# A change to a kernel

A Trainium2 kernel in Tile. Each change is traced through the code before it is run; then its result is given, and at the end why.

## The inputs

From the reference program:

~~~python
D_MODEL = 2048
BATCH = 1
SEQ = 1024
DEPTH = 1
GMLP_CHUNK = 128
GMLP_GROUPS = 4
GMLP_GROUP_DIM = 128
GMLP_WIDTH = GMLP_GROUPS * GMLP_GROUP_DIM
DN_HEADS = 8
DN_HEAD_DIM = 128
DN_WIDTH = DN_HEADS * DN_HEAD_DIM
DN_CONV = 4
DN_CHUNK = 64
XA_HEADS = 4
XA_HEAD_DIM = 128
XA_WIDTH = XA_HEADS * XA_HEAD_DIM
N_MEM = 256
MIX_WIDTH = GMLP_WIDTH + DN_WIDTH + XA_WIDTH
EPS = 1e-6
SEG_WIDTHS = (GMLP_WIDTH, GMLP_WIDTH, GMLP_WIDTH,
              DN_WIDTH, DN_WIDTH, DN_WIDTH, DN_WIDTH, DN_HEADS, DN_HEADS,
              XA_WIDTH, XA_WIDTH)
IN_WIDTH = sum(SEG_WIDTHS)
SPLIT_POINTS = tuple(sum(SEG_WIDTHS[:i + 1]) for i in range(len(SEG_WIDTHS) - 1))
kernel_name = "hybrid_gmlp_gated_deltanet_memxattn_block"
_drawn_inputs = setup_inputs
def setup_inputs(seed: int = 0) -> dict:
    key = jax.random.key(seed)
    ks = jax.random.split(key, 16)
    f32 = jnp.float32
    nrm = lambda k_, shp: jax.random.normal(k_, shp, f32)
    x = nrm(ks[0], (BATCH, SEQ, D_MODEL))
    mem = nrm(ks[1], (BATCH, N_MEM, D_MODEL))
    ln_g = 1.0 + 0.1 * nrm(ks[2], (DEPTH, D_MODEL))
    w_in = nrm(ks[3], (DEPTH, D_MODEL, IN_WIDTH)) * D_MODEL ** -0.5
    gmlp_ln_g = 1.0 + 0.1 * nrm(ks[4], (DEPTH, GMLP_WIDTH))
    gmlp_ln_b = 0.1 * nrm(ks[5], (DEPTH, GMLP_WIDTH))
    gmlp_ws = nrm(ks[6], (DEPTH, GMLP_GROUPS, GMLP_CHUNK, GMLP_CHUNK)) * GMLP_CHUNK ** -0.5
    gmlp_bs = 1.0 + 0.1 * nrm(ks[7], (DEPTH, GMLP_GROUPS, GMLP_CHUNK))
    conv_w = nrm(ks[8], (DEPTH, DN_CONV, 3 * DN_WIDTH)) * DN_CONV ** -0.5
    dn_a_log = jnp.log(jax.random.uniform(ks[9], (DEPTH, DN_HEADS), f32, minval=1.0, maxval=16.0))
    dt = jnp.exp(jax.random.uniform(ks[10], (DEPTH, DN_HEADS), f32,
                                    minval=math.log(1e-3), maxval=math.log(1e-1)))
    dn_dt_bias = dt + jnp.log(-jnp.expm1(-dt))
    dn_norm_g = 1.0 + 0.1 * nrm(ks[11], (DEPTH, DN_HEAD_DIM))
    mem_norm_g = 1.0 + 0.1 * nrm(ks[12], (DEPTH, D_MODEL))
    w_mem_kv = nrm(ks[13], (DEPTH, D_MODEL, 2 * XA_WIDTH)) * D_MODEL ** -0.5
    w_out = nrm(ks[14], (DEPTH, MIX_WIDTH, D_MODEL)) * MIX_WIDTH ** -0.5
    final_g = 1.0 + 0.1 * nrm(ks[15], (D_MODEL,))
    return {"x": x, "mem": mem, "ln_g": ln_g, "w_in": w_in,
            "gmlp_ln_g": gmlp_ln_g, "gmlp_ln_b": gmlp_ln_b, "gmlp_ws": gmlp_ws, "gmlp_bs": gmlp_bs,
            "conv_w": conv_w, "dn_a_log": dn_a_log, "dn_dt_bias": dn_dt_bias, "dn_norm_g": dn_norm_g,
            "mem_norm_g": mem_norm_g, "w_mem_kv": w_mem_kv, "w_out": w_out, "final_g": final_g}
def setup_inputs(seed=0):
    import zlib
    import numpy as np
    out = dict(_drawn_inputs(seed))
    spreads = {}
    factors = {'gmlp_ln_g': 4.471,
     'gmlp_ln_b': 4.129,
     'gmlp_bs': 3.209,
     'mem_norm_g': 8.0,
     'dn_norm_g': 3.029}
    for name, (base, spread) in spreads.items():
        noise = np.random.default_rng([zlib.crc32(name.encode()), seed]).standard_normal(out[name].shape)
        drawn = base * np.exp(spread * noise) if base else spread * noise
        out[name] = __import__('jax').numpy.asarray(drawn.astype(out[name].dtype))
    for name, factor in factors.items():
        out[name] = (out[name] * factor).astype(out[name].dtype)
    return out
~~~

## The kernel

This version passes the check below. Parts that the changes do not touch are left out, as marked.

~~~python
import heapq
import math
from contextlib import ExitStack, contextmanager
import concourse.bass as bass
import concourse.tile as tile
from concourse import mybir
from concourse._compat import with_exitstack
F32 = mybir.dt.float32
F32R = mybir.dt.float32r
AF = mybir.ActivationFunctionType
ALU = mybir.AluOpType
AX = mybir.AxisListType
PSUM = bass.MemoryType.PSUM
DRAM = bass.MemoryType.DRAM
P = 128
# ... lines 16 to 19 left out
HT = 512
NT = HT // P
NMEM = 256
GW, DW, XW = 512, 1024, 512
NG, NH, NX = 4, 8, 4
# ... lines 25 to 37 left out
class Op:
    __slots__ = ("eng", "fn", "args", "kw", "cls", "idx", "cost", "lat", "nbytes", "lock", "n", "succ", "ready", "at",
                 "tab", "lead", "tail")
class Engine:
    def __init__(self, plan, eng, ns):
        self.plan, self.eng, self.ns = plan, eng, ns
    def __getattr__(self, name):
        fn = getattr(self.ns, name)
# ... lines 46 to 56 stand in the diff
        self.seen = {}
        self.heir = {}
        self.users = {}
        self.cls = 5.0
        self.gate = None
        self.bundle = None
# ... lines 63 to 68 left out
    def rank(self, cls):
        old, self.cls = self.cls, cls
        yield
        self.cls = old
# ... lines 73 to 78 left out
    def together(self):
        self.bundle = []
        yield
        self.bundle = None
    def region(self, ap):
        name = ap.tensor.name
        step = list(ap.ap)
# ... lines 86 to 101 left out
        at = {0}
# ... lines 103 to 110 left out
    def add(self, eng, name, fn, args, kw):
        o = Op()
        o.eng, o.fn, o.args, o.kw, o.cls, o.idx = eng, fn, args, kw, self.cls, len(self.ops)
# ... lines 114 to 123 left out
        if self.gate is not None:
            deps.add(self.gate)
        for write, aps in ((False, ins), (True, outs)):
            for ap in aps:
# ... lines 128 to 130 left out
                for e in log:
                    q0, q1, m, w, op = e
                    if p0 < q1 and q0 < p1 and mask & m:
                        if (write or w) and op is not o:
# ... lines 135 to 145 left out
        if eng == "pe" and self.bundle is not None:
# ... lines 147 to 150 left out
        for d in deps:
            if d.lead is not o.lead and o.lead not in d.succ:
# ... lines 153 to 156 left out
    def price(self, o, name, outs, ins):
        out = outs[0]
        n = math.prod(out.shape[1:])
        both = [*outs, *ins]
        psum = any(i.space == PSUM for i in both)
        pointer = any(i.shape[-1] == 1 and math.prod(i.shape[1:]) == 1 for i in ins[1:])
        o.nbytes = o.lock = o.tab = 0
        o.lat = 0.0
        if name == "dma_start":
# ... lines 166 to 179 stand in the diff
            o.cost = (165.0 if psum else 200.0) + 0.82 * n + (105.0 if pointer else 0.0)
            o.cost += 100.0 if "accum_out" in o.kw else 0.0
        elif o.eng == "dve":
            n = max([n] + [math.prod(i.shape[1:]) for i in ins])
            o.cost = (n + 151) / 0.96 + (60.0 if pointer and name == "scalar_tensor_tensor" else 0.0)
            if name == "tensor_scalar" and not psum:
                o.cost = 150.0 + 0.65 * n
            o.lock = not psum and (name.startswith("tensor_") or name == "scalar_tensor_tensor")
            o.lock = o.lock and name != "tensor_reduce"
        else:
            o.lock = 1
            if name in ("memset", "affine_select"):
                o.cost = (100.0 if name == "memset" else 200.0) + 0.83 * n * (1 if name == "memset" else 1.4)
                o.lat = 800.0 if name == "affine_select" else 0.0
            else:
                o.cost = 750.0 + 200.0 * (n - 1) if n < 8 else 200.0 + 2.1 * n
    def run(self, ap):
        n = 1
        for s, k in reversed(list(ap.ap)[ap.space != DRAM :]):
            if k > 1 and s != n:
                break
            n *= k
        return n
    def issue(self):
# ... lines 204 to 208 left out
        for o in self.ops:
            if o.n == 0 and o.lead is o:
                heapq.heappush(soon[o.eng], (0.0, o.idx))
        left = len(self.ops)
        while left:
            best = None
            for e in free:
                if now[e]:
                    t = free[e]
                elif soon[e]:
# ... lines 219 to 221 left out
                if best is None or t < best[0]:
                    best = (t, e)
            t, e = best
            while soon[e] and soon[e][0][0] <= t:
                i = heapq.heappop(soon[e])[1]
                heapq.heappush(now[e], (self.ops[i].cls, i))
            head = self.ops[heapq.heappop(now[e])[1]]
            for o in (head, *head.tail):
# ... lines 230 to 234 left out
                end = t + o.cost
                if o.lock:
                    held[e] = end
                free[e] = end - min(self.OVERLAP[e], 0.5 * o.cost)
                done = end + o.lat
                if o.nbytes:
# ... lines 241 to 279 left out
):
# ... lines 281 to 284 left out
    ps = ctx.enter_context(tc.tile_pool(name="ps", bufs=1, space=PSUM))
    dr = ctx.enter_context(tc.tile_pool(name="dr", bufs=1, space=DRAM))
    R = Plan(nc)
    V, S, G, PE, Q = R.dve, R.act, R.pool, R.pe, R.sp
    rank, behind = R.rank, R.behind
    def C(shape, name, dt=F32):
        return sb.tile(list(shape), dt, name=name, tag=name)[:]
    def DT(shape, name, dt=F32):
        return dr.tile(list(shape), dt, name=name, tag=name)[:]
    class Ring:
        def __init__(self, tag, n, shape, pool=sb, dt=F32):
            self.bufs = [pool.tile(list(shape), dt, name=f"{tag}{i}", tag=f"{tag}{i}")[:] for i in range(n)]
# ... lines 297 to 315 left out
        R.users[t.tensor.name] = []
        R.heir[t.tensor.name] = old.tensor.name
# ... lines 318 to 328 left out
        R.users[t.tensor.name] = []
# ... lines 330 to 336 left out
    ring = {t: Slots(t, 2, [P, HT]) for t in ("kT", "qT", "vs", "kd", "ai")}
# ... lines 338 to 347 left out
    dnr = Ring("dn", 4, [P, HT], pool=ps)
# ... lines 349 to 359 left out
    G.affine_select(out=ident, in_=ident, compare_op=ALU.not_equal, fill=1.0, base=0,
                    pattern=[[-1, P]], channel_multiplier=1)
# ... lines 362 to 373 left out
    def mm(a, lhs, rhs, start, stop, cls=9):
        with rank(cls):
            return PE.matmul(a, lhs, rhs, start=start, stop=stop, skip_group_check=True)
    def triple(a, l, r, start, stop, cls=9):
# ... lines 378 to 394 left out
    states, steps, tblk = C([P, NH * P], "states"), C([P, HT], "steps"), C([P, 2 * NT, 64], "tblk")
    R.users[states.tensor.name] = []
# ... lines 397 to 405 left out
        for sl in parts or kv_parts(k):
            Q.dma_start(kvraw[k % 4][:, sl], w_mem_kv[k * P : (k + 1) * P, sl])
    def load_x(tt, tag, after=(None,) * 4):
# ... lines 409 to 412 left out
    y1 = C([P, 2 * NT, 32], "y1")
    rows = y1.rearrange("p c m -> p (c m)")[:, 0:P]
# ... lines 415 to 442 left out
    def spread_mem(q, parts=(range(4),)):
        h, l = (ring[t](F32R).rearrange("p (k n) -> p k n", k=4) for t in ("gt", "inv"))
        for ks in parts:
            for mt in range(2):
# ... lines 447 to 449 left out
                sl, k4 = slice(mt * P, (mt + 1) * P), slice(ks[0], ks[-1] + 1)
# ... lines 451 to 482 left out
    for k in range(KT):
# ... lines 484 to 494 left out
        for h in range(NX):
            sl = slice(h * P, (h + 1) * P)
            triple(ka[h][:, :NMEM], (hi[:, sl], lo[:, sl]), (mh[:, kk], ml[:, kk]), k == 0, k == KT - 1)
        for mt in range(2):
            sl = slice(mt * P, (mt + 1) * P)
# ... lines 500 to 517 left out
        if k == 7:
# ... lines 519 to 522 left out
            PE.matmul(pt[:, 0:NMEM], ones, dg, start=True, stop=True)
            S.copy(rmb, pt[:, 0:NMEM])
# ... lines 525 to 530 left out
    kv_d = DT([2, NX, P, 2, NMEM], "kvd")
    with rank(1):
        kfs = [t[:, i * NMEM : (i + 1) * NMEM] for t in (ring["xr"](), ring["xr"]()) for i in range(2)]
        for h in range(NX):
            S.copy(kfs[h], ka[h][:, :NMEM])
    for h in range(NX):
        V.tensor_tensor(out=kfs[h], in0=kfs[h], in1=rmb, op=ALU.mult)
    for mt in range(2):
        t = [ring["ai"](F32R) for _ in range(2)]
        S.activation(t[0], va[mt], AF.Copy, scale=rm[mt])
        V.scalar_tensor_tensor(t[1], va[mt], rm[mt], t[0], op0=ALU.mult, op1=ALU.subtract)
# ... lines 542 to 552 left out
    R.gate = kvmark[-1]
    G.affine_select(out=utri, in_=ones, compare_op=ALU.is_ge, fill=0.0, base=0,
                    pattern=[[1, P]], channel_multiplier=-1)
    Q.dma_start(rows[0:96], conv_w.rearrange("k (c p) -> (k c) p", p=P))
    Q.dma_start(rows[96:100], gmlp_ln_g[0].rearrange("(c p) -> c p", p=P))
    Q.dma_start(rows[100:104], gmlp_ln_b[0].rearrange("(c p) -> c p", p=P))
    Q.dma_start(rows[104:105], dn_norm_g)
# ... lines 560 to 565 left out
    pt = dnr()
    PE.transpose(pt[:, 0:105], rows[0:105], ident[0:105, 0:105])
    cw = C([P, 96], "cw")
    col2 = C([P, 9], "col2")
    S.copy(cw, pt[:, 0:96])
    S.copy(col2, pt[:, 96:105])
# ... lines 572 to 574 left out
    R.users[abw.tensor.name] = []
    abv = abw.rearrange("p (k c) -> p k c", c=32)
    G.memset(abv[:, :, 16:32], 0.0)
    V.tensor_copy(abv[:, :, 0:16], abf)
    st = [states[:, h * P : (h + 1) * P] for h in range(NH)]
    R.gate = None
    NJ = NH // 2
# ... lines 582 to 588 stand in the diff
    gv_d = [DT([P, NG, HT], f"gvd{h}") for h in range(2)]
    mix2_d = [[DT([2, P, HT], f"mixd{h}_{k}") for k in range(KT // 2)] for h in range(2)]
    mix_d = [[t[i] for t in ts for i in range(2)] for ts in mix2_d]
    set1 = list(range(NG, NG + NH))
    set2 = list(range(NG)) + list(range(NG + NH, KT))
    hs_d = [DT([NH, P, HT], f"hsd{i}") for i in range(4)]
    s2_d = [[DT([2, P, HT], f"sd{j}_{i}") for i in range(4)] for j in range(NH // 2)]
    s_d = [[t[k] for t in ts] for ts in s2_d for k in range(2)]
    def over(bufs):
        r = Ring("", 0, None)
        r.bufs = bufs
        return r
# ... lines 601 to 605 left out
    def prep1(i):
        tt = NT + i
# ... lines 608 to 610 left out
        for q in range(2):
            a, b, c, d, e = (pieces() for _ in range(5))
# ... lines 613 to 617 left out
            with R.together():
                for u, pair in enumerate(((c, a), (d, b))):
                    for kk in range(4):
                        for n, t in enumerate(pair):
                            g = 2 * n + kk % 2
                            PE.matmul(abp[g * 32 : g * 32 + 32, i * P : (i + 1) * P], abv[:, 4 * q + NH * u + kk],
# ... lines 624 to 632 left out
        with rank(1):
            S.activation(y, y, AF.Silu)
    abts = [C([P, NT, 2 * NH], f"abt{hf}") for hf in range(2)]
    y2 = C([P, 2 * NT, 64], "y2")
    G.memset(y2, 0.0)
    r3, ww = ([steps[:, i * P : (i + 1) * P] for i in two] for two in ((0, 1), (2, 3)))
# ... lines 639 to 645 stand in the diff
        NU = NT * NH
        sc = scs[hf]
        beta, gg, gc, egl, edk, ngb = (sc[:, i] for i in range(6))
        w0, w1, w2, w3, w4, egc = (sc[:, i] for i in range(6, 12))
        abt = abts[hf]
        with rank(1):
            S.activation(beta, abt[:, :, NH:], AF.Tanh, scale=0.5)
            V.tensor_scalar(beta, beta, 1.0, 0.5, op0=ALU.add, op1=ALU.mult)
            V.tensor_tensor(out=w0, in0=abt[:, :, 0:NH], in1=rep(dtb, NT), op=ALU.add)
# ... lines 655 to 666 left out
            V.tensor_tensor(out=gg, in0=w0, in1=rep(nal, NT), op=ALU.mult)
            dp = dnab()
            ggf = gg.rearrange("p t h -> p (t h)")
            PE.matmul(dp[:, 0:NU], utri, ggf, start=True, stop=True)
            PE.matmul(dp[:, NU : 2 * NU], ones, ggf, start=True, stop=True)
            gcf = gc.rearrange("p t h -> p (t h)")
# ... lines 673 to 677 left out
            S.activation(egc, gc, AF.Exp)
            V.tensor_scalar(ngb, egc, -1.0, None, op0=ALU.mult)
            V.tensor_scalar(w0, gc, -1.0, None, op0=ALU.mult)
            tp = dnab()
            PE.transpose(tp[0:NU, 0:P], gcf, ident)
# ... lines 683 to 685 left out
            PE.transpose(tp[0:NU, 0:P], egc.rearrange("p t h -> p (t h)"), ident)
            V.tensor_copy(gr, tp[0:NU, 0:P])
            Q.dma_start(ecs[hf].rearrange("t h p -> (t h) p"), gr)
        for h in range(NH):
            e = tok(ring["E"]())
            Q.dma_start(e, gcs[hf][:, h].partition_broadcast(P))
            G.affine_select(out=e, in_=e, compare_op=ALU.is_ge, fill=NEG, base=0,
                            pattern=[[0, NT], [1, P]], channel_multiplier=-1)
            for tt in range(NT):
# ... lines 695 to 697 left out
    def to_tokens(*pairs):
        with R.together():
            for src, tp in pairs:
                for tt in range(NT):
                    PE.transpose(tp[:, tt * P : (tt + 1) * P], src[:, tt * P : (tt + 1) * P], ident)
        return [tok(tp) for src, tp in pairs]
    def conv(which, h, hf, o):
# ... lines 705 to 707 left out
        if hf == 0:
            G.memset(xr[:, 0:3], 0.0)
# ... lines 710 to 716 left out
    def by_token(o, src, scale):
        for tt in range(NT):
            S.activation(o[:, tt], src[:, tt], AF.Copy, scale=scale[:, tt : tt + 1])
    def sumsq(o, src):
        for tt in range(NT):
            S.activation(jk[:, 0:P], src[:, tt], AF.Square, accum_out=o[:, tt : tt + 1])
    def qk(h, hf, tiles, hs, gt, bank):
# ... lines 724 to 731 left out
        V.tensor_tensor(out=hs[:, 3], in0=hs[:, 2], in1=edk[:, :, h], op=ALU.mult)
# ... lines 733 to 741 left out
        V.tensor_tensor(out=hs[:, 4], in0=hs[:, 4], in1=hs[:, 1], op=ALU.mult)
        ch, cl = (ring["inv"](F32R).rearrange("p (t s c) -> p t s c", s=2, c=P) for _ in range(2))
        for i, src in enumerate((k, q)):
            split_to(ch[:, :, i], cl[:, :, i], tok(src), V)
        for t2 in range(NT // 2):
            d = bank
            for j in range(2):
                tt = 2 * t2 + j
                triple(d[:, j * 2 * P : (j + 1) * 2 * P], (ch[:, tt, 0], cl[:, tt, 0]), (ch[:, tt], cl[:, tt]),
                       True, True, R.cls)
            dv = d.rearrange("p (t s c) -> p t s c", s=2, c=P)
            ts = slice(2 * t2, 2 * t2 + 2)
            V.tensor_tensor(out=gt[:, ts], in0=dv[:, :, 0], in1=e[:, ts], op=ALU.mult)
            V.tensor_tensor(out=ai[:, ts], in0=dv[:, :, 1], in1=e[:, ts], op=ALU.mult)
        V.tensor_tensor(out=q, in0=q, in1=vs.rearrange("p t c -> p (t c)"), op=ALU.mult)
    def blocks_out(gt, n):
        gv = gt.rearrange("p h t i -> p (h t) i")
        gdr = [DT([8, 32, 32], f"gdr{n}_{b}") for b in range(4)]
        for b in range(4):
            sl = slice(b * 32, (b + 1) * 32)
            with rank(1):
                Q.dma_start(gdr[b].rearrange("c j i -> j c i"), gv[sl, :, sl])
# ... lines 764 to 778 stand in the diff
                            pattern=[[1, 32], [-1, 32]], channel_multiplier=0)
        with rank(cls):
            for j in range(31):
                n1, m = 31 - j, j + 1
                tv = tmp[:, 0 : n1 * m].rearrange("p (n m) -> p n m", m=m)
# ... lines 784 to 859 stand in the diff
        heads = []
        for i, h in enumerate(hp):
            kd, ai, vs = (t[:, tt] for t in rest[i])
            at = 2 * i if scan_banks[0] is scan_banks[1] else 0
            d = [scan_banks[i][:, (at + k) * P : (at + k + 1) * P] for k in range(2)]
            heads.append((st[h], qs[i][:, sl], ks[i][:, sl], kd, ai, vs, ut[:, i, tt], *d, r3[i], ww[i],
                          egl[:, tt, h : h + 1], ngb[:, tt, h : h + 1]))
        first, last = hf == tt == 0, (hf, tt) == (1, NT - 1)
        with rank(1):
            if not first:
                with R.together():
                    for s, q, k, kd, ai, vs, u, d0, d1, r, w, e, n in heads:
                        PE.matmul(d0, k, s, start=True, stop=True)
                for s, q, k, kd, ai, vs, u, d0, d1, r, w, e, n in heads:
                    V.scalar_tensor_tensor(r, d0, n, vs, op0=ALU.mult, op1=ALU.add)
            with R.together():
                for s, q, k, kd, ai, vs, u, d0, d1, r, w, e, n in heads:
                    PE.matmul(d1, u, vs if first else r, start=True, stop=True)
            for s, q, k, kd, ai, vs, u, d0, d1, r, w, e, n in heads:
                S.activation(w, d1, AF.Copy, scale=-1.0)
            with R.together():
                if not last:
                    for s, q, k, kd, ai, vs, u, d0, d1, r, w, e, n in heads:
                        PE.matmul(d1, kd, w, start=True, stop=True)
                for s, q, k, kd, ai, vs, u, d0, d1, r, w, e, n in heads:
                    if not first:
                        PE.matmul(d0, q, s, start=True, stop=False)
                    PE.matmul(d0, ai, w, start=first, stop=True)
            for s, q, k, kd, ai, vs, u, d0, d1, r, w, e, n in heads:
                if first:
                    V.tensor_copy(s, d1)
                elif not last:
                    V.scalar_tensor_tensor(s, s, e, d1, op0=ALU.mult, op1=ALU.add)
            for s, q, k, kd, ai, vs, u, d0, d1, r, w, e, n in heads:
                S.copy(vs, d0)
    def heads_out(hf, hp, hss, rest):
        obs = [vs for kd, ai, vs in rest]
        for hs, ob in zip(hss, obs):
# ... lines 898 to 901 left out
        for h, ob, bank in zip(hp, obs, scan_banks):
            (tp,) = to_tokens((ob.rearrange("p t c -> p (t c)"), bank))
            if h < NJ:
                S.activation(ob, tp, AF.Copy, scale=col2[:, 8:9])
                Q.dma_start(tok(o_d[hf][h]), ob)
            else:
                e, y = sums(), ob.rearrange("p t c -> p (t c)")
                Q.dma_start(e, g_d[hf][h - NJ])
                V.scalar_tensor_tensor(ob, tp, col2[:, 8:9], tok(e), op0=ALU.mult, op1=ALU.mult)
                head_done(h, hf, y)
    def front(p, hf, banks):
        hp = (2 * p, 2 * p + 1)
        gt = ring["gt"]().rearrange("p (h t i) -> p h t i", h=2, i=P)
        for i, h in enumerate(hp):
            tiles, hs = front_sets(), ring["hs"]()
            conv(1, h, hf, tiles[1])
            conv(0, h, hf, tiles[0])
            qk(h, hf, tiles, hs, gt[:, i], banks[i])
            V.tensor_copy(late_hs[:, hf, h], hs[:, 0:5:4])
# ... lines 921 to 932 stand in the diff
            V.tensor_copy(hss[-1][:, 0:5:4], late_hs[:, hf, h])
            for d, t in zip(late_d[hf][h], tiles):
                Q.dma_start(t, d)
# ... lines 936 to 950 stand in the diff
    late_hs = C([P, 2, NH, 2, NT], "lhs")
    def halves(t):
        n = t.shape[1] // 2
        return [t[:, i * n : (i + 1) * n] for i in range(2)]
    def quarters(t):
# ... lines 956 to 958 left out
    pieces = over(ring["tn"].bufs + [ring["kT"]() for _ in range(2)] + x1)
    with rank(4):
        for i in range(NT):
# ... lines 962 to 964 left out
    with rank(1):
        S.copy(ab, abp)
        for tt in range(NT):
            PE.transpose(tp[:, tt * P : (tt + 1) * P], ab[:, tt * P : (tt + 1) * P], ident)
        for hf, abt in enumerate(abts):
            lo, hi = (tok(tp)[:, :, i * 32 : i * 32 + 2 * NH] for i in (2 * hf, 2 * hf + 1))
            S.copy(abt, lo)
            V.tensor_tensor(out=abt, in0=abt, in1=hi, op=ALU.add)
    decays(0)
    early = [t for t in [ring["gt"](), ring["gt"](), ring["inv"]()] for t in halves(t)]
    lefts_lo = over([*halves(own(alq[2], "ll", "alo2", 4 * HT)), own(ah3[0], "lm", "ahi30", 2 * HT)])
    lefts_hi = over(halves(own(ahq[2], "lh", "ahi2", 4 * HT)))
    obs = quarters(heir(alq[3], "obs", "alo3"))
    ob = over(obs)
# ... lines 979 to 981 left out
    raw, rlo, rhi = map(over, (raws, rlos, rhis))
    wide6 = acc + dnr.bufs[2:4]
    def load2(ts, src):
        if len(ts) == 1:
            n = ts[0].shape[1] // 2
            Q.dma_start(ts[0].rearrange("p (k n) -> p k n", n=n), src)
        else:
            for t, x_ in zip(ts, src):
                Q.dma_start(t, x_)
        return ts
    def split_in(lo, hi, src=None):
        with rank(2):
            split_to(hi, lo, lo.bitcast(F32) if src is None else src, V)
        return hi, lo
    def add(o, a, b, cls=1):
        with rank(cls):
# ... lines 998 to 1000 left out
    def seven(left, right, banks, takes, order, rows=False, last=False, first=0):
        for n, key in enumerate(order):
            c, m = divmod(key, 10)
            bank = banks(key)
            def product(t, i, a, ws, part=None):
                for u in range(2):
                    l, (hi, lo) = a[u], ws
                    o = bank[t]
                    if rows:
                        l = [x_[:, t * P : (t + 1) * P] for x_ in l]
# ... lines 1011 to 1049 left out
    def loaded(src, tiles=None):
# ... lines 1051 to 1069 left out
    def m_left(m, js, tiles=None):
# ... lines 1071 to 1134 left out
    def rights_of(columns):
        return rights_made([
            (lo, width, lambda i, b, j, k=1, at=at, width=width: blk(w_in, NH * i + j, at[b], k, width))
            for lo, (width, at) in zip((0, 2 * HT), columns)
        ])
    def ahead(columns, dst):
        def take(t, a):
            o = hand_over()
            with rank(1):
                S.copy(o, a)
            with rank(3):
                Q.dma_start(dst[t], o)
        seven(held_left, [rights_of(columns)], lambda m: wide6, {2: take}, (2,))
    def project_stage(columns, done, dest=None, left=h_left, first_yu=None, then=None, made=None, **how):
# ... lines 1149 to 1151 left out
        if made:
            for y, src in zip(yus, made):
                with rank(4):
                    Q.dma_start(y, src)
        def keep(o, a):
            with rank(1):
                S.copy(o, a)
        def fin(hf, b, t, a, y=None):
            o = dest(hf, t) if dest and b == 1 else ob()
            if y is None:
# ... lines 1162 to 1175 left out
        rights, at = [rights_of(columns)], 0
# ... lines 1177 to 1182 left out
    def to_heads(h0):
        def done(hf, b, t, y):
            which, h = (b, h0 + t) if t < NJ else (2, h0 + 2 * b + t - NJ)
            Q.dma_start(p_d[which][h][:, hf * HT : (hf + 1) * HT], y)
        return done
    def heads_of(h0):
        c, half = h0 * P, HT // 2
        return (HT, (C_Q + c, C_K + c)), (half, (C_DV + c, C_DV + c + half))
    hand_over = over([ring["ai"]() for k in range(2)] + halves(ring["inv"]()))
    zv = ((HT, (C_DZ + HT, C_DZ)), (HT // 2, (C_V, C_V + HT // 2)))
    NA = 1
    def others():
        for cs, d in zip((heads_of(NJ), zv)[:NA], yu_d):
# ... lines 1196 to 1202 stand in the diff
    vs01 = halves(heir(ah3[1], "sm", "ahi31", 2 * HT))
    os = heir(alq[1], "os", "alo1")
    own_set = quarters(os)
    back_sets = [[ring[tag]() for tag in ("qT", "kT", "kd", "ai", "vs")] for k in range(2)]
    front_sets = over([own_set, *back_sets])
    sums = over(vs01)
# ... lines 1209 to 1227 stand in the diff
        for t, x_ in zip(ts, (mix_d[0][set1[j]], mix_d[1][set1[j]], mix_d[1][set2[j]])):
            Q.dma_start(t, x_)
        V.tensor_tensor(out=d, in0=c, in1=d, op=ALU.add)
        Q.dma_start(s_d[j][0], d)
        V.tensor_tensor(out=c, in0=a, in1=c, op=ALU.subtract)
        Q.dma_start(s_d[j][2], c)
        V.tensor_tensor(out=a, in0=d, in1=a, op=ALU.subtract)
        Q.dma_start(s_d[j][1], a)
        Q.dma_start(c, mix_d[0][set2[j]])
        V.tensor_tensor(out=c, in0=c, in1=a, op=ALU.subtract)
        Q.dma_start(s_d[j][3], c)
    def head_done(h, hf, y):
        Q.dma_start(mix_d[hf][NG + h], y)
        if hf == 1 and h >= NJ:
# ... lines 1242 to 1246 left out
    def mix_done(j, hf, y):
        Q.dma_start(mix_d[hf][set2[j]], y)
        if hf == 1 and j >= NJ:
            with rank(2.4):
                a, b, c = (sums() for _ in range(3))
                for t, x_ in zip((a, b, c), (s_d[j][2], mix_d[1][set1[j]], mix_d[0][set2[j]])):
                    Q.dma_start(t, x_)
# ... lines 1254 to 1263 left out
        V.tensor_tensor(out=y, in0=y, in1=e, op=ALU.mult)
# ... lines 1265 to 1268 left out
    def spatial(hf):
        vts = over(vs01)
        for tt in range(NT):
            x_ = vts()
            Q.dma_start(tok(x_), gv_d[hf][:, :, tt * P : (tt + 1) * P])
            bank = dnr.bufs[1]
            for g in range(NG):
                PE.transpose(bank[:, g * P : (g + 1) * P], tok(x_)[:, g], ident)
# ... lines 1277 to 1284 left out
            for g in range(NG):
                Q.dma_start(v_d[hf][g][:, tt], v[:, g * P : (g + 1) * P])
    def gated(hf, b, t, y):
        if t < NJ:
            (gate_late, gate)[b](hf, t, y)
# ... lines 1290 to 1296 stand in the diff
    wt = tok(ring["E"]())
    Q.dma_start(wt, gmlp_ws[0].rearrange("g t s -> t g s"))
    tp = dnr.bufs[1]
    for g in range(NG):
        PE.transpose(tp[:, g * P : (g + 1) * P], wt[:, g], ident)
    for g in range(NG):
        V.tensor_tensor(out=wsT[g], in0=tp[:, g * P : (g + 1) * P], in1=utri, op=ALU.mult)
    tp = dnr.bufs[1]
    for g in range(NG):
        sl = slice(g * P, (g + 1) * P)
        PE.matmul(tp[:, sl], ones, wsT[g], start=True, stop=True)
# ... lines 1308 to 1321 stand in the diff
            Q.dma_start(x_d[c][hf][t], y)
            return
        e = el()
        Q.dma_start(e, x_d[c][hf][t])
        V.tensor_tensor(out=y, in0=y, in1=e, op=ALU.mult)
        mix_done(j, hf, y)
    seen = set()
    def gmlp(hf, g, y):
# ... lines 1330 to 1332 left out
        for tt in range(NT):
            PE.matmul(hand[:, tt * P : (tt + 1) * P], vg[:, tt], wsT[g], start=True, stop=True)
        with rank(1):
            V.scalar_tensor_tensor(vg, tok(hand), col2[:, g : g + 1], rep(bt[g], NT), op0=ALU.mult, op1=ALU.add)
        S.activation(y, y, AF.Gelu_apprx_tanh)
        V.tensor_tensor(out=y, in0=y, in1=t, op=ALU.mult)
# ... lines 1339 to 1342 left out
    def blocks(c0, c1, *dones, dest=None):
        project_stage(((HT, (c0, c1)),), lambda hf, b, t, y: dones[b](hf, t, y), dest)
    blocks(C_U, C_Z, gmlp, gmlp_gate)
    sm = 1.0 / math.sqrt(P)
    mkT, mv = [], []
    for n, (tag, to) in enumerate((("gt", mkT), ("inv", mv))):
        for i in range(NX // 2):
            t = ring[tag](F32R).rearrange("p (h s m) -> p h s m", h=2, s=2)
            G.dma_start(t, kv_d[n, 2 * i : 2 * i + 2].rearrange("h p s m -> p h s m"))
            to += [t[:, 0], t[:, 1]]
    xab = [heir(b, f"xa{i}", f"ut{i}", 2 * HT, F32R) for i, b in enumerate(ring["ut"].bufs)]
    xat = [t[:, i * HT : (i + 1) * HT] for t in xab for i in range(2)]
    xat += [heir(b, f"xb{i}", f"xr{i}", HT + 3, F32R)[:, 0:HT] for i, b in enumerate(ring["xr"].bufs)]
    cqs = [[ring[tag]() for tag in tags for k in range(2)] for tags in (("kT", "qT"), ("vs", "kd"))]
    sums = over([t.rearrange("p c m -> p (c m)") for t in (y2, tblk)] + ring["tn"].bufs)
    def attend(hf, h, y):
        cq, pT = xat[0:2], (xat[2:4], xat[4:6])
        with rank(1.5):
            split_to(*cq, y, V)
            for t2 in range(2):
                d = dnr()
                for j in range(2):
                    tt = 2 * t2 + j
                    sl = slice(tt * P, (tt + 1) * P)
                    dj = d[:, j * NMEM : (j + 1) * NMEM]
                    PE.matmul(dj, cq[0][:, sl], mkT[h][:, 0], start=True, stop=False)
                    PE.matmul(dj, cq[0][:, sl], mkT[h][:, 1], start=False, stop=False)
                    PE.matmul(dj, cq[1][:, sl], mkT[h][:, 0], start=False, stop=True)
# ... lines 1371 to 1386 left out
                for m in range(2):
                    sl = slice(t2 * 2 * P, (t2 + 1) * 2 * P)
                    split_to(pT[m][0][:, sl], pT[m][1][:, sl], tp[:, 2 * m * P : (2 * m + 2) * P], V)
            d = dnr()
            for m in range(2):
                sl = slice(m * P, (m + 1) * P)
# ... lines 1393 to 1401 left out
    blocks(C_CZ, C_CQ, attn_gate, attend, dest=lambda hf, t: cqs[hf][t])
# ... lines 1403 to 1406 left out
    def close(half_, t):
        r, r0 = ssy[half_][t], half_ * HT + t * P
        V.scalar_tensor_tensor(r[:, 4:5], r[:, 3:4], 1.0 / D, r[:, 4:5], op0=ALU.mult, op1=ALU.add)
        rsqrt_to(r[:, 5:6], r[:, 4:5])
        for c in (3, 0, 1, 2):
            y = ys[half_][t][c]
            to = Q
# ... lines 1414 to 1417 left out
            else:
                S.activation(y, y, AF.Copy, scale=r[:, 5:6])
                if half_ == 0 and t >= 2:
                    to = S
            to.dma_start(out[r0 : r0 + P, c * HT : (c + 1) * HT], y)
    def square(half_, t, c):
        S.activation(jk, ys[half_][t][c], AF.Square, accum_out=ssy[half_][t][:, c : c + 1])
# ... lines 1425 to 1435 left out
    for cp, tiles in enumerate(out_set):
        for (hf, b), ts in tiles.items():
# ... lines 1438 to 1440 left out
        (hf, b), r0 = key, key[0] * HT + t * P
# ... lines 1442 to 1452 left out
        def more(m, key, after=None):
# ... lines 1454 to 1461 left out
        def final(m, key, c, after=None):
# ... lines 1463 to 1511 left out
    for i, (shape, dtype) in enumerate(_OUTS):
# ... lines 1513 to 1519 left out
~~~

## The check

Each version is built for the chip and then run in the instruction-level simulator with its race detector on. The run must end, and the outputs must be finite and agree with the reference within bounds. A version can fail by a data race, a semaphore race, a deadlock, NaN or inf, wrong values, a read of memory that it has not written, or a refusal by the build. The simulator fills memory that was never written with NaN and refuses most reads of bytes that still belong to an earlier tile. Tile gives a tile its slot at its first write; tiles of one tag take their slots in the order in which the code first writes them, while other ready work may be reordered; a deadlock over slots is found when the kernel is built.

## Change 1, to the kernel above

~~~diff
--- before.py
+++ after.py
@@ -46,11 +46,11 @@
         return lambda *a, **k: self.plan.add(self.eng, name, fn, a, k)
 class Plan:
     SEEN = {"pe": 55.0, "act": 35.0, "dve": 35.0, "pool": 78.0, "sp": 60.0}
-    SLACK = 300.0
+    SLACK = 200.0
     OVERLAP = {"pe": 0.0, "act": 90.0, "dve": 80.0, "pool": 50.0, "sp": 0.0}
     DMA_RATE = 350.0
-    DMA_FIXED = 3500.0
-    SWITCH = 250.0
+    DMA_FIXED = 4200.0
+    SWITCH = 400.0
     TABLE, HOLD = 1300.0, 6000.0
     def __init__(self, nc):
         self.ops = []
@@ -166,14 +166,14 @@
             o.cost = {"sp": 490.0, "act": 100.0, "pool": 800.0}[o.eng]
             rows = math.prod(out.shape[:-1])
             src = ins[0]
-            o.nbytes = max(4 * math.prod(out.shape), 512 * rows)
-            if min(self.run(out), self.run(src)) < HT:
-                o.nbytes *= 1.28
+            o.nbytes = max(4 * math.prod(out.shape), 256 * rows)
             if out.space != DRAM and list(src.ap)[0][0] == 0:
-                o.lat = 1500.0
+                o.nbytes *= 3.0
+            elif P <= min(self.run(out), self.run(src)) < HT:
+                o.nbytes *= 1.1
         elif o.eng == "pe":
             passes = 1 if ins[0].dtype == F32R else 2 if name == "transpose" else 4
-            o.cost = max(13.3 + n / 2.4 * passes, 222.0 if passes == 4 else 110.0) if out.shape[0] == P else 30.0
+            o.cost = max(13.3 + n / 2.4 * passes, 222.0 if passes == 4 else 110.0) if out.shape[0] == P else 55.0 if n == P else 24.0
             o.lat = 175.0
         elif o.eng == "act":
             o.tab = FITS.get(o.args[2], 0) if name == "activation" else 0
@@ -582,7 +582,7 @@
     p_d = [[DT([P, SEQ], f"pd{w}_{h}") for h in range(NH)] for w in range(3)]
     g_d = [[DT([P, HT], f"gd{hf}_{h}") for h in range(NJ)] for hf in range(2)]
     late_d = [[[DT([P, HT], f"late{hf}_{h}_{i}") for i in range(4)] for h in range(NH)] for hf in range(2)]
-    gt_d = [[DT([P, 2 * HT], f"gtd{hf}_{p}") for p in range(NJ)] for hf in range(2)]
+    gg_d = [DT([P, 2 * NT * NJ, P], f"ggd{i}") for i in range(2)]
     o_d = [[DT([P, HT], f"od{h}_{i}") for i in range(NJ)] for h in range(2)]
     x_d = [[[DT([P, HT], f"xd{c}{h}_{i}") for i in range(NJ)] for h in range(2)] for c in range(2)]
     v_d = [[DT([P, NT, P], f"vd{h}_{g}") for g in range(NG)] for h in range(2)]
@@ -639,7 +639,7 @@
     scs = [C([P, 12, NT, NH], f"sc{hf}") for hf in range(2)]
     gcs, ecs = ([DT([NT, NH, P], f"{n}{hf}") for hf in range(2)] for n in ("gcd", "ecd"))
     e_d = [[DT([P, NT, P], f"ed{hf}_{h}") for h in range(NH)] for hf in range(2)]
-    scan_banks, work = dnr.bufs[0:2], over(dnr.bufs[0:2])
+    scan_banks = dnr.bufs[0:2]
     dnab = over(scan_banks)
     abp, turn_bank = scan_banks[0], over(scan_banks[1:2])
     def decays(hf):
@@ -764,15 +764,13 @@
         return gdr
     def flat(start, *aps):
         start(*(a.rearrange("p a b -> p (a b)") for a in aps))
-    def inverse(gdrs, n, cls):
-        nr = 32 * len(gdrs)
-        gd = ring["inv"]()[0:nr].rearrange("p (a b) -> p a b", b=32)
+    def inverse(gdrs, gg, n, cls):
+        gd, ti = (ring["inv"]().rearrange("p (a b) -> p a b", b=32) for _ in range(2))
         for i, gdr in enumerate(gdrs):
             for b in range(4):
                 with rank(1):
-                    flat(Q.dma_start, gd[i * 32 + b * 8 : i * 32 + (b + 1) * 8], gdr[b])
-        ti = ring["inv"]()[0:nr].rearrange("p (a b) -> p a b", b=32)
-        tmp = itmp[0:nr]
+                    flat(Q.dma_start, gd[b * 32 + i * 8 : b * 32 + (i + 1) * 8], gdr[b])
+        tmp = itmp
         with rank(4):
             G.memset(ti, 0.0)
             G.affine_select(out=ti, in_=ti, compare_op=ALU.not_equal, fill=1.0, base=0,
@@ -784,76 +782,98 @@
                 V.tensor_tensor(out=tv, in0=bc(gd[:, j, j + 1 :], m), in1=rep(ti[:, j, 0:m], n1), op=ALU.mult)
                 V.tensor_tensor(out=ti[:, j + 1 :, 0:m], in0=ti[:, j + 1 :, 0:m], in1=tv, op=ALU.add)
             V.tensor_copy(gd.rearrange("p i m -> p m i"), ti)
-        tdr, udr = ([DT([32, 32, 32], f"{t}{n}_{i}") for i in range(len(gdrs))] for t in ("tdr", "udr"))
-        for i in range(len(gdrs)):
-            with rank(1):
-                flat(Q.dma_start, tdr[i], ti[i * 32 : (i + 1) * 32])
-                flat(Q.dma_start, udr[i], gd[i * 32 : (i + 1) * 32])
-        return list(zip(tdr, udr))
-    def levels(gt, tdr, udr):
-        NB = 2 * NT
-        def twos(a):
-            v = a.rearrange("p (q e) m -> p q e m", e=2)
-            return v[:, :, 0], v[:, :, 1]
-        g = gt.rearrange("p h t i -> p (h t) i")
-        ut = ring["ut"]().rearrange("p (h t i) -> p h t i", h=2, i=P)
-        t, u = tblk, ut.rearrange("p h t i -> p (h t) i")
-        (ge, go), (te, to), (ue, uo) = twos(g), twos(t), twos(u)
-        def blocks_in(dst, src, b, e=slice(0, NB)):
-            Q.dma_start(dst, src[b * NB : (b + 1) * NB][e].rearrange("c i j -> i c j"))
-        even, odd = slice(0, NB, 2), slice(1, NB, 2)
-        G.memset(ue[32:64, :, 64:96], 0.0)
+        tdr, udr = (DT([P, 32, 32], f"{t}{n}") for t in ("tdr", "udr"))
         with rank(1):
-            Q.dma_start(ge[64:P, :, 0:64], go[0:64, :, 64:P])
-            blocks_in(t[0:32, :, 0:32], tdr, 0)
-            blocks_in(to[64:96, :, 0:32], tdr, 2, even)
-            blocks_in(to[64:96, :, 32:64], tdr, 2, odd)
+            flat(Q.dma_start, tdr, ti)
+            flat(Q.dma_start, udr, gd)
+        return levels(gg, tdr, udr, n)
+    def levels(gg, tdr, udr, n):
+        d0, d1 = dnr.bufs[0:2]
+        uu = DT([32, 64, 32], f"uu{n}")
+        u64 = DT([32, 64, 64], f"u64{n}")
+        ga, ub = (ring["inv"]() for _ in range(2))
+        gc, tc_, uc, yc = (t.rearrange("p (k m) -> p k m", m=32) for x_ in (ga, ub) for t in halves(x_))
+        tlo, uhi = (ring["gt"]().rearrange("p (k m) -> p k m", m=64) for _ in range(2))
+        ux, du, dt = (t.rearrange("p (k m) -> p k m", m=32) for t in (tblk.rearrange("p c m -> p (c m)"), d0, d1))
+        pair = (du, dt)
+        g64, y = (t.rearrange("p (k m) -> p k m", m=64) for t in (ga, ub))
+        dy = [d.rearrange("p (x m) -> p x m", m=64) for d in (d0, d1)]
+        low = lambda q: slice(32 * q, 32 * q + 32)
+        half = lambda q: slice(64 * q, 64 * q + 64)
+        def turn_in(dst, src):
+            Q.dma_start(dst, src.rearrange("k i j -> i k j"))
+        def some(d, h, w):
+            return d[16 * h : 16 * h + 16].rearrange("(x w) i j -> w x i j", w=2)[w]
+        with rank(1):
+            G.memset(tlo, 0.0)
+            G.memset(uhi, 0.0)
+            for b in range(2):
+                for h in range(2):
+                    sl, r0 = low(2 * b + h), 64 * b + 16 * h
+                    Q.dma_start(gc[sl], gg[low(2 * b), 16 * h : 16 * h + 16, low(2 * b + 1)])
+                    turn_in(tc_[sl], tdr[r0 : r0 + 16])
+                    turn_in(uc[sl], udr[r0 + 32 : r0 + 48])
+            for v in range(2):
+                for q in range(2):
+                    for h in range(2):
+                        turn_in(tlo[low(2 * v + q), 8 * h : 8 * h + 8, low(q)], some(tdr[low(q)], h, h ^ v))
+                        turn_in(uhi[low(2 * v + q), 8 * h : 8 * h + 8, low(q)], some(udr[low(2 + q)], h ^ v, v))
+            with R.together():
+                for k in range(16):
+                    for r in range(4):
+                        PE.matmul(du[low(r), k], gc[low(r), k], tc_[low(r), k], start=True, stop=True)
+            S.copy(yc, du)
+            for v in range(2):
+                for h in range(2):
+                    src = gg[half(0), 16 * h : 16 * h + 16, half(1)].rearrange("j (x w) i -> w j x i", w=2)[h ^ v]
+                    Q.dma_start(g64[half(v), 8 * h : 8 * h + 8], src)
+            with R.together():
+                for k in range(16):
+                    x_, w = divmod(k, 2)
+                    for r in range(4):
+                        b, h = divmod(r, 2)
+                        to = low(2 * w + 1 - b)
+                        PE.matmul(pair[h ^ w][to, x_], yc[low(r), k], uc[low(r), k], start=True, stop=True)
+                    for h in range(2):
+                        to = low(2 * (h ^ w) + 1)
+                        PE.matmul(pair[w][to, 8 + x_], uc[low(h), k], yc[low(h), k], start=True, stop=True)
+            for v in range(2):
+                for w in range(2):
+                    h = v ^ w
+                    S.copy(tlo[low(2 * v + 1), 8 * h : 8 * h + 8, low(0)], pair[w][low(2 * v + 1), 8:16])
+                    V.tensor_copy(uhi[low(2 * w), 8 * v : 8 * v + 8, low(1)], pair[v][low(2 * w), 0:8])
+                S.copy(ux[:, 8 * v : 8 * v + 8], pair[v][:, 0:8])
+                for w in range(2):
+                    Q.dma_start(some(uu, v ^ w, w).rearrange("x i j -> i x j"), ux[half(w), 8 * v : 8 * v + 8])
+            sides = [(x_, h, w, h ^ w) for x_ in range(8) for h in range(2) for w in range(2)]
+            with R.together():
+                for x_, h, w, v in sides:
+                    k = 8 * h + x_
+                    PE.matmul(dy[v][half(w), x_], g64[half(v), k], tlo[half(v), k], start=True, stop=True)
+            S.copy(y[:, 0:8], dy[0])
+            V.tensor_copy(y[:, 8:16], dy[1])
+            with R.together():
+                for x_, h, w, v in sides:
+                    k = 8 * v + x_
+                    PE.matmul(dy[w][half(h), x_], y[half(w), k], uhi[half(w), k], start=True, stop=True)
+            f = tlo.rearrange("p (x w) m -> p w x m", w=2)
+            S.copy(f[:, 0], dy[0])
+            V.tensor_copy(f[:, 1], dy[1])
+            for h in range(2):
+                Q.dma_start(u64[16 * h : 16 * h + 16].rearrange("k i j -> i k j"), tlo[half(h)])
+        return udr, uu, u64
+    def load_u(blocks, e):
+        udr, uu, u64 = blocks
+        ut = ring["ut"]()
+        u = ut.rearrange("p (c i) -> p c i", i=P)
+        cs = slice(8 * e, 8 * e + 8)
+        with rank(1):
             for b in range(4):
                 sl = slice(b * 32, (b + 1) * 32)
-                blocks_in(u[sl, :, sl], udr, b)
-            blocks_in(te[32:64, :, 32:64], tdr, 1, even)
-            blocks_in(te[64:96, :, 0:32], tdr, 0, odd)
-            blocks_in(te[96:P, :, 32:64], tdr, 1, odd)
-            blocks_in(ue[0:32, :, 64:96], udr, 2, odd)
-            blocks_in(ue[32:64, :, 96:P], udr, 3, odd)
-        d = work()
-        d32 = d[:, 0 : NB * 32].rearrange("p (c m) -> p c m", m=32)
-        with R.together():
-            for c in range(NB):
-                for b in (0, 64):
-                    tc = to[64:96, c // 2, c % 2 * 32 : c % 2 * 32 + 32] if b else t[0:32, c, 0:32]
-                    PE.matmul(d32[b + 32 : b + 64, c], g[b : b + 32, c, b + 32 : b + 64], tc, start=True, stop=True)
-        for b in (0, 64):
-            S.copy(y1[b + 32 : b + 64], d32[b + 32 : b + 64])
-        G.memset(ge[0:64, :, 0:64], 0.0)
-        G.memset(ge[64:P, :, 64:P], 0.0)
-        du = work()
-        d32 = du[:, 0 : NB * 32].rearrange("p (c m) -> p c m", m=32)
-        de, do = twos(d32)
-        with R.together():
-            for c in range(NB):
-                for b in (0, 64):
-                    PE.matmul(d32[b : b + 32, c], y1[b + 32 : b + 64, c], u[b + 32 : b + 64, c, b + 32 : b + 64],
-                              start=True, stop=True)
-                b = c % 2 * 64 + 32
-                PE.matmul(d32[b : b + 32, c], u[32:64, c, 32:64], y1[32:64, c], start=True, stop=True)
-        S.copy(te[32:64, :, 0:32], de[32:64])
-        S.copy(te[96:P, :, 0:32], do[96:P])
-        S.copy(ue[0:32, :, 96:P], do[64:96])
-        for b in (64, 0):
-            S.copy(u[b : b + 32, :, b + 32 : b + 64], d32[b : b + 32])
-        z = y2.rearrange("p (q e) m -> p q (e m)", e=2)
-        d = work()[:, 0 : NB * 32].rearrange("p (q m) -> p q m", m=64)
-        for q in range(NB // 2):
-            PE.matmul(d[:, q], ge[:, q], te[:, q], start=True, stop=True)
-        S.copy(z[64:P, :, 0:64], d[64:P])
-        S.copy(z[0:64, :, 64:P], d[0:64])
-        d = work()[:, 0 : NB * 32].rearrange("p (q m) -> p q m", m=64)
-        for q in range(NB // 2):
-            PE.matmul(d[:, q], z[:, q], ue[:, q, 64:P], start=True, stop=True)
-        S.copy(ue[0:64, :, 64:P], d[0:64])
-        S.copy(uo[0:64, :, 64:P], d[64:P])
-        return ut
+                Q.dma_start(u[sl, :, sl], udr[b * 32 + 8 * e : b * 32 + 8 * e + 8].rearrange("c i j -> i c j"))
+            for d, r0, n in ((uu[cs, 32:64], 0, 32), (uu[cs, 0:32], 64, 32), (u64[cs], 0, 64)):
+                Q.dma_start(u[r0 : r0 + n, :, r0 + n : r0 + 2 * n], d.rearrange("c i j -> i c j"))
+        return ut.rearrange("p (h t i) -> p h t i", h=2, i=P)
     def scan_step(hf, hp, tt, qs, ks, rest, ut):
         egl, ngb = scs[hf][:, 3], scs[hf][:, 5]
         sl = slice(tt * P, (tt + 1) * P)
@@ -921,12 +941,11 @@
             for d, t in zip(late_d[hf][h], tiles[:4]):
                 Q.dma_start(d, t)
         gdr = blocks_out(gt, f"{hf}{p}")
-        Q.dma_start(gt_d[hf][p].rearrange("p (h t i) -> p h t i", h=2, i=P), gt)
+        e = 8 * (2 * hf + p % 2)
+        Q.dma_start(gg_d[p // 2][:, e : e + 8], gt.rearrange("p h t i -> p (h t) i"))
         return gdr
-    def front_late(p, hf, inv):
+    def front_late(p, hf):
         hp = (2 * p, 2 * p + 1)
-        gt = ring["gt"]()
-        Q.dma_start(gt, gt_d[hf][p])
         qs, ks, hss, rest = [], [], [], []
         for h, tiles in zip(hp, back_sets):
             hss.append(ring["hs"]())
@@ -936,15 +955,14 @@
             qs.append(tiles[0])
             ks.append(tiles[1])
             rest.append([tok(t) for t in tiles[2:]])
-        return hf, hp, gt.rearrange("p (h t i) -> p h t i", h=2, i=P), qs, ks, hss, rest, inv
-    def values(hf, hp, gt, qs, ks, hss, rest, inv):
+        return hf, hp, qs, ks, hss, rest
+    def values(hf, hp, qs, ks, hss, rest):
         for i, h in enumerate(hp):
             v = ring["tn"]()
             conv(2, h, hf, v)
             bank = scan_banks[i]
             by_token(rest[i][2], to_tokens((v, bank))[0], hss[i][:, 4])
-    def back(hf, hp, gt, qs, ks, hss, rest, inv, ut=None):
-        ut = ut or levels(gt, *inv)
+    def back(hf, hp, qs, ks, hss, rest, ut):
         for tt in range(NT):
             scan_step(hf, hp, tt, qs, ks, rest, ut)
         heads_out(hf, hp, hss, rest)
@@ -1196,7 +1214,7 @@
             ahead(cs, d)
     project_stage(heads_of(0), to_heads(0), left=held_left, first_yu=early, first=2, then=others)
     decays(1)
-    for u in (*ring["ut"].bufs, tblk):
+    for u in ring["ut"].bufs:
         G.memset(u, 0.0)
     abh = heir(abw, "sq", "abw", KT * 32)
     itmp = abh[:, 0 : HT // 2]
@@ -1209,19 +1227,19 @@
     with rank(2.6):
         gdrs = [front(p, hf, scan_banks) for hf in range(2) for p in range(2)]
     project_stage(heads_of(NJ), to_heads(NJ), made=yu_d[0] if NA > 0 else None)
-    inv = inverse(gdrs, "a", 1.9)
+    inv = inverse(gdrs, gg_d[0], "a", 1.9)
     front_sets = over([own_set])
-    scan_banks, work = [dnr.bufs[0]] * 2, over(dnr.bufs[0:1])
+    scan_banks = [dnr.bufs[0]] * 2
     gdrs = []
     def back_of(p, hf, inv):
-        state = front_late(p, hf, inv)
-        ut = levels(state[2], *state[-1])
+        state = front_late(p, hf)
+        ut = load_u(inv, 2 * hf + p % 2)
         values(*state)
         back(*state, ut)
     with rank(2.6):
         for hf in range(2):
             for n in range(2):
-                back_of(n, hf, inv[hf * 2 + n])
+                back_of(n, hf, inv)
                 gdrs.append(front(2 + n, hf, [dnr.bufs[1]] * 2))
     def all_sums(j, ts):
         a, c, d = ts
@@ -1290,7 +1308,7 @@
         else:
             Q.dma_start(gv_d[hf][:, 2 * b + t - NJ], y)
     project_stage(zv, gated, made=yu_d[1] if NA > 1 else None)
-    inv = inverse(gdrs, "b", 1.9)
+    inv = inverse(gdrs, gg_d[1], "b", 1.9)
     wsT, bt = ([t[:, 2 * HT + g * P : 2 * HT + (g + 1) * P] for g in range(NG)] for t in raws)
     bsb = ring["E"]()
     Q.dma_start(bsb, gmlp_bs[0].rearrange("g t -> (g t)").partition_broadcast(P))
@@ -1308,14 +1326,14 @@
         V.scalar_tensor_tensor(bt[g], tp[:, sl], col2[:, 4 + g : 5 + g], bsb[:, sl], op0=ALU.mult, op1=ALU.add)
     for hf in range(2):
         spatial(hf)
-    scan_banks, work = dnr.bufs[0:2], over(dnr.bufs[2:3])
+    scan_banks = dnr.bufs[0:2]
     hand = dnr.bufs[3]
     wide = acc
     el = over([abh[:, 0:HT], ring["tn"].bufs.pop()])
     with rank(2.6):
         for hf in range(2):
             for n in range(2):
-                back_of(2 + n, hf, inv[hf * 2 + n])
+                back_of(2 + n, hf, inv)
     def both(c, j, hf, t, y):
         if (c, hf, t) not in seen:
             seen.add((c, hf, t))
~~~

### Trace

1. Hunks in order.
- `SLACK`, `DMA_FIXED`, `SWITCH`, `price`: cost figures of `Plan`.
- `gt_d` becomes `gg_d`, two DRAM tiles [128, 32, 128].
- `work` is dropped in three places.
- `inverse`: `gd` rows become `b*32 + i*8`; one `tdr` and one `udr` [128, 32, 32]; it calls `levels`.
- `levels`: rewritten for 32 instances; two "inv" tiles, two "gt" tiles, `tblk`, banks `dnr.bufs[0:2]`, DRAM `uu`, `u64`.
- `load_u`: new, fills a "ut" buffer.
- `front` stores into `gg_d[p//2][:, e:e+8]`; `front_late`, `values` and `back` lose `gt` and `inv`.
- The memset of `tblk` is removed.
- The calls pass `gg_d[0]`, `gg_d[1]` and index `2*hf + p%2`.

2. Do the instance numbers agree? `gdrs` is built hf-major, so i = 2*hf + p%2, and row `b*32 + 8i + c` is block b of instance n = 8i + c. `front` uses `e = 8 * (2 * hf + p % 2)`: 0, 8, 16, 24 for (hf,p) = (0,0), (0,1), (1,0), (1,1). Pairs p = 2, 3 do the same in `gg_d[1]`. All 32 columns are stored before each `inverse` call. Four `gdrs` times four b times 8 rows fill all 128 partitions of `gd`.

3. First matmul group. With r = 2b + h and r0 = 64b + 16h, r0 is 0, 16, 64, 80.
- `tc_` holds T block 2b of instances 16h+k.
- `uc` comes from rows 32, 48, 96, 112, so U block 2b+1; the last slice 112:128 is in bounds.
- `gc` is `gg[low(2b), ·, low(2b+1)]`.
- `du[low(r), k]` = gcᵀ·tc, the product that fed `y1` before.

Sixteen k of 32 columns make 512 fp32, one bank, written on all four quadrants before `S.copy(yc, du)`.

4. Can two row tiles hit one bank and quadrant? The Trainium skill, "PSUM — Partial Sum Buffer", quotes a vendor warning that different row tiles may not access one bank at once. Its measured failure between two TensorE writes is for one bank × quadrant, and it reports other engine pairs clean on different quadrants.
- Group 1: quadrant r gets row tile r only.
- Group 2, bank 0, w=0: r=0→q1, r=2→q0, h=0 (row 0)→q1, h=1 (row 1)→q3. For w=1: r=1→q3, r=3→q2. So q0:row 2, q1:row 0, q2:row 3, q3:row 1.
- Group 2, bank 1, w=0: r=1→q1, r=3→q0. For w=1: r=0→q3, r=2→q2, h=0→q3, h=1→q1. Again one row tile per quadrant.
- Groups 3 and 4: `dy[v]` takes `half(v)` operands only, `dy[w]` takes `half(w)` only.

Between groups 1 and 2 the q1 owner of bank 0 changes from row 1 to row 0, but group 2 reads `yc`, so it waits for `S.copy(yc, du)`. Groups 3 and 4 overwrite banks that the preceding copies read, and Tile orders that write-after-read. On the bank × quadrant reading there is no collision. The whole-bank wording remains a residual risk for groups 1 and 2.

5. Are unwritten PSUM bytes read after group 2? Slots 0:8 are written on all four quadrants of both banks (step 4), and `S.copy(ux[:, 8v:8v+8], pair[v][:, 0:8])` reads exactly those. Slots 8:16 are written on q1 and q3, and are read only as `pair[w][low(2 * v + 1), 8:16]`. Every matmul is `start=True, stop=True`, so the clearing of written-bits damages no open sum.

6. Do the 64-blocks line up?
- `tlo` half v, slot 8h+x, holds instance 16h+2x+(h^v). The T21 copy takes bank w, quadrant 2v+1, written for h = v^w and k = 2x+w: instance 16h+2x+w with w = h^v. For v=1, w=0: h=1, instances 16, 18 … 30, and `some(tdr, 1, 0)` gives the same list.
- `uhi` half w, slot 8v+x, holds 16(v^w)+2x+w. Quadrant 2w means b=1 and bank v = h^w, so the instance is the same.
- The zero corners come from `G.memset(tlo, 0.0)` and `G.memset(uhi, 0.0)`.
- `g64` half v, slot 8h+x, picks `[h ^ v]`, matching `tlo`.
- Group 3 puts instance 16h+2x+w in `dy[v][half(w), x]`, copied to `y` slot 8v+x. Group 4 pairs `y[half(w), 8v+x]` with `uhi[half(w), 8v+x]`, the same instance.
- The result `dy[w][half(h), x]` goes through `f[:, w]` to `tlo` slot 2x+w, then to `u64[16h + 2x + w]`.

The product is (G12ᵀ·Tlo)ᵀ·Uhi, as in the removed code.

7. Aliases. `g64` covers all 1024 columns of `ga`, over `gc` and `tc_`, whose last reader, group 1, is written earlier. `y` covers `ub`, over `uc` and `yc`, last read in group 2. `f` overwrites `tlo` after group 3 has read it. Each pair lies inside one tile, and the program order is the wanted one.

8. `uu` and `load_u`. `ux[half(w)]` has b=1 (quadrant 2w) in rows 0:32 and b=0 in rows 32:64. `load_u` puts `uu[cs, 32:64]` at r0=0 and `uu[cs, 0:32]` at r0=64, which is right. The four (v,w) stores cover all 32 instances. For e=3, b=3, `udr[120:128]` is in bounds. After `G.memset(u, 0.0)` nothing writes the blocks of `ut` below its diagonal blocks, and they stay zero. The removed memset of `ue[32:64, :, 64:96]` is not missed, since `u64` overwrites rows 0:64, columns 64:128.

9. Removed `tblk` memset. `ux` is 16×32 = 512 columns, each half fully written by its copy before the DMAs that read it. The printed later uses through `sums` begin with a DMA into the tile.

10. Slots. The definitions of the "inv" and "gt" rings are left out. With two slots each, which the paired tiles require, `ga` and `ub` follow `gd` and `ti`, which are released by the stores to `udr` and `tdr`; those stores need nothing from `levels`. `tlo` and `uhi` follow two `gt` tiles of `front`, released after `blocks_out` and the `gg_d` store. Later fronts wait for `levels`, and `levels` waits for none of them, so no cycle is visible.

11. Legality and neighbours. Operands and outputs start at partitions 0, 32, 64 or 96, the positions that the Trainium skill, "TensorE: Matmul & The Clock Gate", allows. GpSimd touches SBUF only, the DMAs touch no PSUM, their transposed views sit on the DRAM side, and no DMA casts. Group 1 writes the whole of bank 0 and group 2 every quadrant of bank 1, so both overlap the full-partition writes of the scan and of `qk` and are ordered behind them. SBUF use does not grow. `Plan.region` is partly left out, so the effect of the new costs on issue order cannot be traced, and no remaining use of `work` is printed.

12. Weighing. No printed line gives a certain fault. The riskiest new access is `PE.matmul(pair[h ^ w][to, x_], ...)`, four row tiles into two banks. It is closed by `to = low(2 * w + 1 - b)` together with the bank choice `h ^ w`, which give each bank × quadrant one row tile. What remains is a stricter whole-bank check (a race) or a reordering under the new costs. The forecast is a pass.

Verdict before the run: it passes the check (chance of passing: 79 in 100).

### Result

The version passed the check.

## Why change 1 passed

A near version failed with a data race:

~~~text
PsumBankConflict: PSUM bank conflict (core 0): PE WRITE(dn1_112) and the earlier PE WRITE(dn1_112) both use PSUM bank 5, partitions 64-95, and nothing orders them: the earlier instruction is PE instruction #3063 and engine PE is only synchronized with PE instructions through #3030. PSUM collision: two Tensor Engine matmuls from different row tiles (stationary operands at SBUF partitions 96 and 64, tiling mode 32x32) write the same PSUM bank quadrant (partitions 64-95 and 64-95) without ordering. The PE array runs different row tiles of one tiling mode concurrently; on trn2 this is NRT error 1004 (PSUM_COLLISION) at 4 or more fp32 columns per matmul and silently wrong sums at 1-2 columns.
[cut]
~~~

From that version to this one (the hunks that bear on the fault; 4 others are left out):

~~~diff
--- before.py
+++ after.py
@@ -790,10 +790,11 @@
     def levels(gg, tdr, udr, n):
         d0, d1 = dnr.bufs[0:2]
-        u10, u23 = (DT([32, 32, 32], f"{t}{n}") for t in ("ulo", "uhi"))
+        uu = DT([32, 64, 32], f"uu{n}")
         u64 = DT([32, 64, 64], f"u64{n}")
         ga, ub = (ring["inv"]() for _ in range(2))
         gc, tc_, uc, yc = (t.rearrange("p (k m) -> p k m", m=32) for x_ in (ga, ub) for t in halves(x_))
         tlo, uhi = (ring["gt"]().rearrange("p (k m) -> p k m", m=64) for _ in range(2))
-        ux, dt, du = (t.rearrange("p (k m) -> p k m", m=32) for t in (tblk.rearrange("p c m -> p (c m)"), d0, d1))
+        ux, du, dt = (t.rearrange("p (k m) -> p k m", m=32) for t in (tblk.rearrange("p c m -> p (c m)"), d0, d1))
+        pair = (du, dt)
         g64, y = (t.rearrange("p (k m) -> p k m", m=64) for t in (ga, ub))
         dy = [d.rearrange("p (x m) -> p x m", m=64) for d in (d0, d1)]
@@ -823,37 +824,37 @@
                         PE.matmul(du[low(r), k], gc[low(r), k], tc_[low(r), k], start=True, stop=True)
             S.copy(yc, du)
-            for h in range(2):
-                Q.dma_start(g64[half(h)], gg[half(0), 16 * h : 16 * h + 16, half(1)])
+            for v in range(2):
+                for h in range(2):
+                    src = gg[half(0), 16 * h : 16 * h + 16, half(1)].rearrange("j (x w) i -> w j x i", w=2)[h ^ v]
+                    Q.dma_start(g64[half(v), 8 * h : 8 * h + 8], src)
             with R.together():
-                for turned_ in (0, None, 1):
-                    for k in range(0, 16, 2):
-                        for b in (1, 0):
-                            for h in range(2):
-                                r = low(2 * b + h)
-                                if turned_ is not None:
-                                    w = h ^ turned_
-                                    PE.matmul(du[low(2 * w + 1 - b), 8 * h + k // 2], yc[r, k + w], uc[r, k + w],
-                                              start=True, stop=True)
-                                elif b == 0:
-                                    for c in (k, k + 1):
-                                        PE.matmul(dt[low(2 * h + 1), c], uc[r, c], yc[r, c], start=True, stop=True)
-            for i in range(2):
-                S.copy(tlo[low(2 * i + 1), :, low(0)], dt[low(2 * i + 1)])
-                V.tensor_copy(uhi[low(2 * i), :, low(1)], du[low(2 * i)])
-                S.copy(ux[low(2 * i + 1)], du[low(2 * i + 1)])
-            for w in range(2):
-                for d, t in ((u10, ux[low(2 * w + 1)]), (u23, uhi[low(2 * w), :, low(1)])):
-                    Q.dma_start(every(d, w).rearrange("x i j -> i x j"), t)
-            sides = [(x_, h, w) for x_ in range(8) for h in range(2) for w in range(2)]
+                for k in range(16):
+                    x_, w = divmod(k, 2)
+                    for r in range(4):
+                        b, h = divmod(r, 2)
+                        to = low(2 * w + 1 - b)
+                        PE.matmul(pair[h ^ w][to, x_], yc[low(r), k], uc[low(r), k], start=True, stop=True)
+                    for h in range(2):
+                        to = low(2 * (h ^ w) + 1)
+                        PE.matmul(pair[w][to, 8 + x_], uc[low(h), k], yc[low(h), k], start=True, stop=True)
+            for v in range(2):
+                for w in range(2):
+                    h = v ^ w
+                    S.copy(tlo[low(2 * v + 1), 8 * h : 8 * h + 8, low(0)], pair[w][low(2 * v + 1), 8:16])
+                    V.tensor_copy(uhi[low(2 * w), 8 * v : 8 * v + 8, low(1)], pair[v][low(2 * w), 0:8])
+                S.copy(ux[:, 8 * v : 8 * v + 8], pair[v][:, 0:8])
+                for w in range(2):
+                    Q.dma_start(some(uu, v ^ w, w).rearrange("x i j -> i x j"), ux[half(w), 8 * v : 8 * v + 8])
+            sides = [(x_, h, w, h ^ w) for x_ in range(8) for h in range(2) for w in range(2)]
             with R.together():
-                for x_, h, w in sides:
-                    k = 2 * x_ + w
-                    PE.matmul(dy[h][half(w), x_], g64[half(h), k], tlo[half(h), k], start=True, stop=True)
+                for x_, h, w, v in sides:
+                    k = 8 * h + x_
+                    PE.matmul(dy[v][half(w), x_], g64[half(v), k], tlo[half(v), k], start=True, stop=True)
             S.copy(y[:, 0:8], dy[0])
             V.tensor_copy(y[:, 8:16], dy[1])
             with R.together():
-                for x_, h, w in sides:
-                    x2 = 8 * h + x_
-                    PE.matmul(dy[w][half(h), x_], y[half(w), x2], uhi[half(w), x2], start=True, stop=True)
+                for x_, h, w, v in sides:
+                    k = 8 * v + x_
+                    PE.matmul(dy[w][half(h), x_], y[half(w), k], uhi[half(w), k], start=True, stop=True)
             f = tlo.rearrange("p (x w) m -> p w x m", w=2)
             S.copy(f[:, 0], dy[0])
~~~

The exposed place is the second matmul group of `levels`, where four 32×32 row tiles write PSUM side by side. The message states the rule: two TensorE matmuls from different row tiles of one tiling mode may not write one bank quadrant unordered. The Trainium skill, "PSUM — Partial Sum Buffer", measures the same for bank × quadrant; the vendor sentence it quotes says whole bank, which is stricter.

In the near version `du` lay on `d1`, the message's `dn1_112`, and took `PE.matmul(du[low(2 * w + 1 - b), 8 * h + k // 2], yc[r, k + w], ...)` with `w = h ^ turned_`. For b=1, w=1 the output is partitions 64-95. It was written from r=3 (h=1, `turned_` 0, SBUF partition 96) and from r=2 (h=0, `turned_` 1, partition 64). These are the message's 96 and 64, so likely its pair. Disjoint columns and the `turned_ = None` matmuls between the two sweeps order nothing.

For w=1, the passing line `PE.matmul(pair[h ^ w][to, x_], ...)` sends r=3 to bank 0 and r=2 to bank 1. Quadrants 0 to 3 are then owned by rows 2, 0, 3, 1 in bank 0 and 3, 1, 2, 0 in bank 1. The lines `pair[w][to, 8 + x_]` keep those owners. Whether whole-bank sharing is safe on a chip: not run.

The trace in hindsight. Step 4 decided it: its table of one row tile per bank × quadrant recounts correctly and covers the very hazard that failed the near version. Step 10 rested on the left-out definitions of the "inv" and "gt" rings and assumed two slots each. Step 9 could not see every use of `sums`, and step 11 could not trace `Plan.region`. The pass settles the slot doubt and the reordering under the new costs for this build, and shows that the checker applies bank × quadrant, not whole bank. It leaves the vendor's whole-bank wording open for the chip.

To carry over. When a change packs matmuls from several row tiles of one tiling mode into shared PSUM banks, tabulate the stationary start partition for every bank × quadrant over the whole unordered group, and require one row tile in each cell. Different columns, or other matmuls issued in between, do not separate two row tiles.
